# A change to a kernel

A Trainium2 kernel in Tile. Each change is traced through the code before it is run; then its result is given, and at the end why.

## The inputs

From the reference program:

~~~python
D_MODEL = 2048
BATCH = 1
SEQ = 256
DEPTH = 2
CHUNK = 64
Q_BLOCK = 128
N_A_LAYERS = DEPTH // 2
N_B_LAYERS = DEPTH - N_A_LAYERS
EPS = 1e-6
GLA_HEADS = 4
GLA_QK_DIM = D_MODEL // 2
GLA_V_DIM = D_MODEL
GLA_DK = GLA_QK_DIM // GLA_HEADS
GLA_DV = GLA_V_DIM // GLA_HEADS
GLA_GATE_RANK = 16
GLA_GATE_TAU = 16.0
GLA_IN_DIM = 2 * GLA_QK_DIM + 2 * GLA_V_DIM + GLA_GATE_RANK
SB_HEADS = 16
SB_HEAD_DIM = D_MODEL // SB_HEADS
SB_KV_HEADS = 4
SB_GROUP = SB_HEADS // SB_KV_HEADS
SB_KV_DIM = SB_KV_HEADS * SB_HEAD_DIM
D_FF = 4 * D_MODEL
kernel_name = "yoco_gla_stickbreaking_hybrid"
_first_inputs = setup_inputs
_narrow_inputs = setup_inputs
_drawn_inputs = setup_inputs
def setup_inputs(seed: int = 0) -> dict:
    key = jax.random.key(seed)
    ks = jax.random.split(key, 16)
    def nrm(k, shape, fan_in):
        return jax.random.normal(k, shape, jnp.float32) * (fan_in ** -0.5)
    def gain(k, shape):
        return 1.0 + 0.01 * jax.random.normal(k, shape, jnp.float32)
    return {
        "x": jax.random.normal(ks[0], (BATCH, SEQ, D_MODEL), jnp.float32),
        "norm1_g": gain(ks[1], (DEPTH, D_MODEL)),
        "norm2_g": gain(ks[2], (DEPTH, D_MODEL)),
        "gla_w_in": nrm(ks[3], (N_A_LAYERS, D_MODEL, GLA_IN_DIM), D_MODEL),
        "gla_w_gate_up": nrm(ks[4], (N_A_LAYERS, GLA_GATE_RANK, GLA_QK_DIM), GLA_GATE_RANK),
        "gla_b_gate": 0.1 * jax.random.normal(ks[5], (N_A_LAYERS, GLA_QK_DIM), jnp.float32),
        "gla_head_g": gain(ks[6], (N_A_LAYERS, GLA_DV)),
        "gla_w_out": nrm(ks[7], (N_A_LAYERS, GLA_V_DIM, D_MODEL), GLA_V_DIM),
        "kv_norm_g": gain(ks[8], (D_MODEL,)),
        "kv_w": nrm(ks[9], (D_MODEL, 2 * SB_KV_DIM), D_MODEL),
        "sb_w_q": nrm(ks[10], (N_B_LAYERS, D_MODEL, SB_HEADS * SB_HEAD_DIM), D_MODEL),
        "sb_w_out": nrm(ks[11], (N_B_LAYERS, SB_HEADS * SB_HEAD_DIM, D_MODEL), SB_HEADS * SB_HEAD_DIM),
        "mlp_w_up": nrm(ks[12], (DEPTH, D_MODEL, D_FF), D_MODEL),
        "mlp_w_down": nrm(ks[13], (DEPTH, D_FF, D_MODEL), D_FF),
        "final_g": gain(ks[14], (D_MODEL,)),
    }
def setup_inputs(seed=0):
    import zlib
    import numpy as np
    out = dict(_first_inputs(seed))
    spreads = {}
    factors = {'norm1_g': 4.491, 'norm2_g': 5.073, 'gla_head_g': 8.0, 'kv_norm_g': 8.0, 'final_g': 5.561}
    for name, (base, spread) in spreads.items():
        noise = np.random.default_rng([zlib.crc32(name.encode()), seed]).standard_normal(out[name].shape)
        drawn = base * np.exp(spread * noise) if base else spread * noise
        out[name] = __import__('jax').numpy.asarray(drawn.astype(out[name].dtype))
    for name, factor in factors.items():
        out[name] = (out[name] * factor).astype(out[name].dtype)
    return out
def setup_inputs(seed=0):
    out = dict(_narrow_inputs(seed))
    wider = {'norm2_g': 4.46, 'gla_head_g': 4.25, 'kv_norm_g': 9.81, 'final_g': 6.28}
    for name, times in wider.items():
        mean = out[name].mean()
        out[name] = (mean + times * (out[name] - mean)).astype(out[name].dtype)
    return out
def setup_inputs(seed=0):
    import zlib
    import numpy as np
    out = dict(_drawn_inputs(seed))
    spreads = {}
    factors = {}
    for name, (base, spread) in spreads.items():
        noise = np.random.default_rng([zlib.crc32(name.encode()), seed]).standard_normal(out[name].shape)
        drawn = base * np.exp(spread * noise) if base else spread * noise
        out[name] = __import__('jax').numpy.asarray(drawn.astype(out[name].dtype))
    for name, factor in factors.items():
        out[name] = (out[name] * factor).astype(out[name].dtype)
    return out
~~~

## The kernel

This version passes the check below.

~~~python
import math
from contextlib import ExitStack
import concourse.bass as bass
import concourse.tile as tile
from concourse import mybir
from concourse._compat import with_exitstack
F32 = mybir.dt.float32
F32R = mybir.dt.float32r
U32 = mybir.dt.uint32
AF = mybir.ActivationFunctionType
ALU = mybir.AluOpType
AX = mybir.AxisListType
P = 128
D = 2048
KT = D // P
T = 256
NT = T // P
FF = 8192
NQ = FF // D
CH = 512
NCH = D // CH
EPS = 1e-6
GLA_H = 4
DK = 256
DV = 512
TAU = 16.0
LEVELS = (64, 32, 16, 8, 4, 2, 1)
KVH = 4
GRP = 4
HD = 128
@with_exitstack
def yoco_kernel(ctx: ExitStack, tc: tile.TileContext, a: dict):
    nc = tc.nc
    V, S, PE = nc.vector, nc.scalar, nc.tensor
    S.preload_act_table_set("natural_log_exp_and_others")
    const = ctx.enter_context(tc.tile_pool(name="const", bufs=1))
    actp = ctx.enter_context(tc.tile_pool(name="actp", bufs=2))
    wraw = ctx.enter_context(tc.tile_pool(name="wraw", bufs=3))
    wsp = ctx.enter_context(tc.tile_pool(name="wsp", bufs=3))
    tmp = ctx.enter_context(tc.tile_pool(name="tmp", bufs=12))
    half = ctx.enter_context(tc.tile_pool(name="half", bufs=4))
    stat = ctx.enter_context(tc.tile_pool(name="stat", bufs=3))
    psB = ctx.enter_context(tc.tile_pool(name="psB", bufs=2, space=bass.MemoryType.PSUM))
    psA = ctx.enter_context(tc.tile_pool(name="psA", bufs=4, space=bass.MemoryType.PSUM))
    psM = ctx.enter_context(tc.tile_pool(name="psM", bufs=2, space=bass.MemoryType.PSUM))
    def t512(name, dt=F32):
        return tmp.tile([P, 512], dt, tag="t512", name=name)
    def t256(name):
        return half.tile([P, T], F32, tag="t256", name=name)
    def psm(name):
        return psM.tile([P, 512], F32, tag="psM", name=name)
    def act_tile(name, pool=None):
        return (pool or actp).tile([P, KT, 2 * T], F32R, tag="act", name=name)
    pending = []
    given = [0]
    def pump(n=1):
        for _ in range(n):
            while pending:
                try:
                    next(pending[0])
                    break
                except StopIteration:
                    pending.pop(0)
    def drain(n=None):
        while pending and (n is None or given[0] - len(pending) < n):
            pump()
    def give(gen):
        given[0] += 1
        pending.append(gen)
    def out_order(w):
        return [w[c, i] for c in (0, 1) for i in range(3)] + [w[c, 3] for c in (0, 1)] + \
            [w[c, i] for c in (2, 3) for i in range(4)]
    def mlp_order(up, down):
        r = []
        for q in range(NQ):
            r += [up[q * KT + f] for f in range(KT)]
            r += [down[q, c, i] for c in range(NCH) for i in range(4)]
        return r
    plan = []
    for hd in range(GLA_H):
        plan += [a["w_q"][2 * hd], a["w_q"][2 * hd + 1], a["w_k"][2 * hd], a["w_k"][2 * hd + 1]]
        if hd == 0:
            plan.append(a["w_a"])
        plan += [a["w_v"][hd, i] for i in range(4)] + [a["w_r"][hd, i] for i in range(4)]
    plan += out_order(a["w_out"])
    plan += mlp_order(a["w_up0"], a["w_down0"])
    plan += [a["w_sk"][n] for n in range(KVH)] + [a["w_sv"][0, i] for i in range(4)]
    plan += [a["w_sq"][f] for f in range(KT)]
    plan += out_order(a["w_so"])
    plan += mlp_order(a["w_up1"], a["w_down1"])
    state = {"n": 0, "raw": None, "place": None}
    ready = []
    def prefetch():
        i = state["n"]
        if i == 2 * len(plan):
            return
        state["n"] += 1
        if i % 2 == 0:
            raw = wraw.tile([P, 2048], F32, tag="raw", name="raw")
            if i < 4:
                for j in range(2):
                    nc.sync.dma_start(raw[:, j * 1024:(j + 1) * 1024], plan[i // 2][:, j * 1024:(j + 1) * 1024])
            else:
                nc.sync.dma_start(raw, plan[i // 2])
            state["raw"] = raw
        part = state["raw"][:, (i % 2) * 1024:(i % 2 + 1) * 1024]
        if state["place"] is None:
            wh = wsp.tile([P, 1024], F32R, tag="wh", name="wh")
            wl = wsp.tile([P, 1024], F32R, tag="wl", name="wl")
        else:
            wh, wl = state["place"].pop(0)
        S.copy(wh, part)
        V.tensor_tensor(wl, part, wh.bitcast(F32), op=ALU.subtract)
        ready.append((wh, wl))
    def next_half():
        while len(ready) < 3:
            n = len(ready)
            prefetch()
            if len(ready) == n:
                break
        return ready.pop(0)
    def unit_t(act, name, steps=1):
        ps = psB.tile([P, 512], F32, tag="psB", name=name)
        for kt in range(KT):
            if kt % 8 == 0:
                wh, wl = next_half()
            o = (kt % 8) * P
            first, last = kt == 0, kt == KT - 1
            def high():
                PE.matmul(ps, wh[:, o:o + P], act[:, kt, :], start=first, stop=last)
            def low():
                PE.matmul(ps[:, 0:T], wl[:, o:o + P], act[:, kt, 0:T], start=False, stop=False)
            if first:
                high()
                low()
            else:
                low()
                high()
            if kt % 8 == 7:
                pump(steps)
        return ps
    def joined(ps, out, rows=P):
        lo = t256("lo")
        S.copy(lo[0:rows], ps[0:rows, T:2 * T])
        V.tensor_tensor(out, ps[0:rows, 0:T], lo[0:rows], op=ALU.add)
    def banks(name):
        return [psA.tile([P, 512], F32, tag="psA", name=f"{name}{t}") for t in range(NT)]
    def half_n(pss, act, kt0, part, tiles=range(NT)):
        wh, wl = part
        for k in range(2):
            kt = kt0 + k
            o = k * CH
            for t in tiles:
                xh = act[:, kt, t * P:(t + 1) * P]
                xl = act[:, kt, T + t * P:T + (t + 1) * P]
                PE.matmul(pss[t], xh, wh[:, o:o + CH], start=kt == 0, stop=False)
                PE.matmul(pss[t], xl, wh[:, o:o + CH], start=False, stop=False)
                PE.matmul(pss[t], xh, wl[:, o:o + CH], start=False, stop=kt == KT - 1)
    def unit_n(pss, act, kg, steps=1):
        for i in range(2):
            half_n(pss, act, 4 * kg + 2 * i, next_half())
            pump(steps)
    def chunk_n(act, name):
        pss = banks(name)
        for kg in range(4):
            unit_n(pss, act, kg)
        return pss
    def rsqrt(u, out):
        n = u.shape[1]
        y = stat.tile([P, n], F32, tag=f"rs_y{n}", name="rs_y")
        z = stat.tile([P, n], F32, tag=f"rs_z{n}", name="rs_z")
        S.activation(y, u, AF.Ln)
        S.activation(y, y, AF.Exp, scale=-0.5)
        V.tensor_tensor(z, y, y, op=ALU.mult)
        V.tensor_tensor(z, z, u, op=ALU.mult)
        V.tensor_scalar(z, z, -0.5, 1.5, op0=ALU.mult, op1=ALU.add)
        V.tensor_tensor(out, y, z, op=ALU.mult)
    ident = const.tile([P, P], F32, name="ident")
    ones = const.tile([P, P], F32, name="ones")
    upper = const.tile([P, P], F32, name="upper")
    sbias = const.tile([P, P], F32, name="sbias")
    gains = const.tile([P, 5, KT], F32, name="gains")
    bgate = const.tile([P, 8], F32, name="bgate")
    gla = ExitStack()
    glap = gla.enter_context(tc.tile_pool(name="glap", bufs=1))
    lmask = glap.tile([P, len(LEVELS) * 64], F32, name="lmask")
    wgate = glap.tile([16, 1024], F32, name="wgate")
    headg = glap.tile([P, DV], F32, name="headg")
    scanm = glap.tile([P, 2 * T], F32, name="scanm")
    alow = glap.tile([16, T], F32, name="alow")
    def g512(kind, bufs, name):
        return glap.tile([P, 512], F32, tag=kind, name=name, bufs=bufs)
    h = const.tile([P, NT, D], F32, name="h")
    G_N1A, G_N2A, G_KV, G_N1B, G_N2B = range(5)
    nc.scalar.dma_start(gains, a["gains"])
    xg = act_tile("xg")
    xr = actp.tile([P, KT, T], F32, tag="act", name="xr")
    for j in range(4):
        nc.scalar.dma_start(xr[:, 4 * j:4 * j + 4], a["xT"][:, 4 * j:4 * j + 4])
    def split_in(kt):
        g = gains[:, G_N1A, kt:kt + 1]
        hi = xg[:, kt, 0:T]
        if kt % 4 == 1:
            V.tensor_scalar(hi, xr[:, kt], g, None, op0=ALU.mult)
        elif kt % 4 == 3:
            nc.gpsimd.tensor_scalar(hi, xr[:, kt], g, None, op0=ALU.mult)
        else:
            S.activation(hi, xr[:, kt], AF.Copy, scale=g)
        V.scalar_tensor_tensor(xg[:, kt, T:2 * T], xr[:, kt], g, hi.bitcast(F32), op0=ALU.mult, op1=ALU.subtract)
    prefetch()
    for kt in range(8):
        split_in(kt)
    prefetch()
    for kt in range(8, KT):
        split_in(kt)
    for t in range(NT):
        nc.scalar.dma_start(h[:, t], a["x"][t * P:(t + 1) * P])
    V.memset(ones, 1.0)
    V.memset(scanm, 1.0)
    V.memset(scanm.rearrange("p (a t) -> p a t", t=P)[:, :, 0:1], 0.0)
    nc.gpsimd.dma_start(ident, a["ident"])
    nc.gpsimd.dma_start(wgate, a["w_gate"])
    nc.gpsimd.dma_start(bgate, a["b_gate"])
    nc.gpsimd.dma_start(lmask, a["lmask"])
    nc.gpsimd.dma_start(headg, a["head_g"].partition_broadcast(P))
    nc.gpsimd.dma_start(upper, a["upper"])
    nc.gpsimd.dma_start(sbias, a["sbias"])
    def squares(ssq, c, tiles=range(NT)):
        for t in tiles:
            junk = t512("junk")
            S.activation(junk, h[:, t, c * CH:(c + 1) * CH], AF.Square, accum_out=ssq[:, t, c:c + 1])
    def rstd_of(ssq, out, n=NT):
        u = stat.tile([P, n], F32, tag=f"u{n}", name="u")
        V.reduce_sum(u, ssq, axis=AX.X)
        V.tensor_scalar(u, u, 1.0 / D, EPS, op0=ALU.mult, op1=ALU.add)
        rsqrt(u, out)
    def spread(col, out, scale):
        ps = psm("spread")
        for t in range(NT):
            dg = half.tile([P, P], F32, tag="dg", name="dg", bufs=2)
            V.tensor_scalar(dg, ident, col[:, t:t + 1], scale, op0=ALU.mult, op1=ALU.mult)
            PE.matmul(ps[:, t * P:(t + 1) * P], ones, dg, start=t == 0, stop=t == NT - 1,
                      skip_group_check=True)
        V.tensor_copy(out, ps[:, 0:T])
    def feed(c, targets):
        for j2 in range(2):
            ps = psm("tr")
            for j in range(2):
                f = c * 4 + j2 * 2 + j
                for t in range(NT):
                    PE.transpose(ps[:, j * T + t * P:j * T + (t + 1) * P], h[:, t, f * P:(f + 1) * P], ident)
            for j in range(2):
                f = c * 4 + j2 * 2 + j
                src = ps[:, j * T:(j + 1) * T]
                for act, gi in targets:
                    g = gains[:, gi, f:f + 1]
                    S.activation(act[:, f, 0:T], src, AF.Copy, scale=g)
                    V.scalar_tensor_tensor(act[:, f, T:2 * T], src, g, act[:, f, 0:T].bitcast(F32),
                                           op0=ALU.mult, op1=ALU.subtract)
    rstd0 = stat.tile([P, NT], F32, tag="rstd", name="rstd0")
    nrstd0 = stat.tile([P, NT], F32, tag="nrstd", name="nrstd0")
    rq2 = stat.tile([P, NT], F32, tag="rq2", name="rq2")
    rbc0 = const.tile([P, T], F32, tag="rbc", name="rbc0")
    def first_rstd():
        ssq0 = stat.tile([P, NT, NCH], F32, tag="ssq", name="ssq0")
        for c in range(NCH):
            squares(ssq0, c)
            yield
        rstd_of(ssq0, rstd0)
        V.tensor_tensor(rq2, rstd0, rstd0, op=ALU.mult)
        V.tensor_scalar(nrstd0, rstd0, -1.0, None, op0=ALU.mult)
        yield
        spread(rstd0, rbc0, 1.0)
    oT = act_tile("oT")
    def scores(hd, qT, kT, st, sx):
        cum = g512("cum", 2, "cum")
        ab = t512("ab")
        mn = t512("mn")
        psg = psm("gate")
        for f in range(2):
            ft = 2 * hd + f
            PE.matmul(psg[:, f * T:(f + 1) * T], wgate[:, ft * P:(ft + 1) * P], alow,
                      start=f == 0, stop=f == 1, skip_group_check=True)
        for f in range(2):
            ft = 2 * hd + f
            sl = slice(f * T, (f + 1) * T)
            S.activation(ab[:, sl], psg[:, sl], AF.Abs, bias=bgate[:, ft:ft + 1])
            V.tensor_scalar(mn[:, sl], psg[:, sl], bgate[:, ft:ft + 1], 0.0, op0=ALU.add, op1=ALU.min)
        yield
        S.activation(ab, ab, AF.Exp, scale=-1.0)
        S.activation(ab, ab, AF.Ln, bias=1.0)
        V.tensor_tensor(mn, mn, ab, op=ALU.subtract)
        yield
        V.tensor_tensor_scan(cum, scanm, mn, 0.0, op0=ALU.mult, op1=ALU.add)
        yield
        cumv = cum.rearrange("p (f t) -> p f t", f=2)
        e = t512("e0").rearrange("p (f t) -> p f t", f=2)
        V.tensor_tensor(e[:, :, 0:P], cumv[:, :, P - 1:P].broadcast_to([P, 2, P]), cumv[:, :, 0:P], op=ALU.subtract)
        V.tensor_copy(e[:, :, P:T], cumv[:, :, P:T])
        S.activation(e, e, AF.Exp, scale=1.0 / TAU)
        V.tensor_tensor(e[:, :, 0:P], e[:, :, 0:P], kT[:, :, 0:P], op=ALU.mult)
        V.tensor_tensor(e[:, :, P:T], e[:, :, P:T], qT[:, :, P:T], op=ALU.mult)
        yield
        psx = psm("cross")
        for i in range(3):
            for f in range(2):
                if i < 2:
                    lhs, rhs = kT[:, f, i * P:(i + 1) * P], qT[:, f, i * P:(i + 1) * P]
                else:
                    lhs, rhs = e[:, f, 0:P], e[:, f, P:T]
                PE.matmul(psx[:, i * P:(i + 1) * P], lhs, rhs, start=i == 0 and f == 0, stop=i == 2 and f == 1,
                          skip_group_check=True)
        for t in range(NT):
            V.tensor_tensor(st[t], psx[:, t * P:(t + 1) * P], ident, op=ALU.mult)
        S.copy(sx, psx[:, 2 * P:3 * P])
        yield
        for lv, s in enumerate(LEVELS):
            if lv % 4 == 0:
                ps = psm("lev").rearrange("p (l t c) -> p l t c", l=4, t=NT)
            n = min(4, len(LEVELS) - lv // 4 * 4)
            e = t512("e")
            ev = e.rearrange("p (a w s) -> p a w s", w=2, s=s)
            cv = cum.rearrange("p (a w s) -> p a w s", w=2, s=s)
            qv = qT.rearrange("p f t -> p (f t)").rearrange("p (a w s) -> p a w s", w=2, s=s)
            kv = kT.rearrange("p f t -> p (f t)").rearrange("p (a w s) -> p a w s", w=2, s=s)
            ref = cv[:, :, 0, s - 1:s].broadcast_to([P, 256 // s, s])
            V.tensor_tensor(ev[:, :, 0], ref, cv[:, :, 0], op=ALU.subtract)
            V.tensor_tensor(ev[:, :, 1], cv[:, :, 1], ref, op=ALU.subtract)
            S.activation(e, e, AF.Exp, scale=1.0 / TAU)
            V.tensor_tensor(ev[:, :, 0], ev[:, :, 0], kv[:, :, 0], op=ALU.mult)
            V.tensor_tensor(ev[:, :, 1], ev[:, :, 1], qv[:, :, 1], op=ALU.mult)
            for t in range(NT):
                for f in range(2):
                    et = e[:, f * T + t * P:f * T + (t + 1) * P]
                    PE.matmul(ps[:, lv % 4, t], et, et.rearrange("p (a w s) -> p a w s", w=2, s=s)[:, :, 1],
                              start=lv % 4 == 0 and t == 0 and f == 0, stop=lv % 4 == n - 1 and t == 1 and f == 1,
                              skip_group_check=True)
            yield
            if lv % 4 == n - 1:
                for l in range(n):
                    r = LEVELS[lv - n + 1 + l]
                    m = lmask[:, (lv - n + 1 + l) * 64:(lv - n + 2 + l) * 64].bitcast(U32)
                    for t in range(NT):
                        V.copy_predicated(st[t].rearrange("p (a w s) -> p a w s", w=2, s=r)[:, :, 1],
                                          m.rearrange("p (a s) -> p a s", s=r),
                                          ps[:, l, t].rearrange("p (a s) -> p a s", s=r))
                yield
    def outputs(hd, st, sx, vv, gs):
        for t in range(NT):
            po = psm("o")
            if t == 0:
                PE.matmul(po, st[0], vv[0], start=True, stop=True)
            else:
                PE.matmul(po, sx, vv[0], start=True, stop=False)
                PE.matmul(po, st[1], vv[1], start=False, stop=True)
            junk = t512("junk")
            so = stat.tile([P, 1], F32, tag="so", name="so")
            S.activation(junk, po, AF.Square, accum_out=so)
            yield
            V.tensor_scalar(so, so, rstd0[:, t:t + 1], 1.0 / DV, op0=ALU.mult, op1=ALU.mult)
            V.tensor_scalar(so, so, rstd0[:, t:t + 1], EPS, op0=ALU.mult, op1=ALU.add)
            fo = stat.tile([P, 1], F32, tag="fo", name="fo")
            rsqrt(so, fo)
            V.tensor_tensor(fo, fo, rstd0[:, t:t + 1], op=ALU.mult)
            V.scalar_tensor_tensor(gs[t], po, fo, gs[t], op0=ALU.mult, op1=ALU.mult)
            yield
        for j2 in range(2):
            ps = psm("otr")
            for j in range(2):
                for t in range(NT):
                    c = (j2 * 2 + j) * P
                    PE.transpose(ps[:, j * T + t * P:j * T + (t + 1) * P], gs[t][:, c:c + P], ident)
            f = hd * 4 + j2 * 2
            pv = ps.rearrange("p (j t) -> p j t", j=2)
            S.copy(oT[:, f:f + 2, 0:T], pv)
            V.tensor_tensor(oT[:, f:f + 2, T:2 * T], pv, oT[:, f:f + 2, 0:T].bitcast(F32), op=ALU.subtract)
            yield
    give(first_rstd())
    for hd in range(GLA_H):
        qT = g512("qk", 4, "qT").rearrange("p (f t) -> p f t", f=2)
        kT = g512("qk", 4, "kT").rearrange("p (f t) -> p f t", f=2)
        for dst in (qT, kT):
            for f in range(2):
                joined(unit_t(xg, "qk"), dst[:, f])
        if hd == 0:
            ps = unit_t(xg, "alow")
            drain()
            araw = t256("araw")
            joined(ps, araw[0:16], rows=16)
            V.tensor_tensor(alow, araw[0:16], rbc0[0:16], op=ALU.mult)
        st = [half.tile([P, P], F32, tag=f"st{t}", name=f"st{t}", bufs=2) for t in range(NT)]
        sx = half.tile([P, P], F32, tag="sx", name="sx", bufs=2)
        give(scores(hd, qT, kT, st, sx))
        ps = chunk_n(xg, "v")
        vv = [g512("vv", 2, f"v{t}") for t in range(NT)]
        for t in range(NT):
            V.tensor_scalar(vv[t], ps[t], rq2[:, t:t + 1], DK ** -0.5, op0=ALU.mult, op1=ALU.mult)
        ps = chunk_n(xg, "r")
        gs = [g512("gs", 3, f"gs{t}") for t in range(NT)]
        for t in range(NT):
            m = t512("m")
            l = t512("l")
            S.activation(m, ps[t], AF.Relu, scale=nrstd0[:, t:t + 1])
            S.activation(l, ps[t], AF.Abs, scale=rstd0[:, t:t + 1])
            S.activation(l, l, AF.Exp, scale=-1.0)
            S.activation(l, l, AF.Ln, bias=1.0)
            V.tensor_tensor(l, l, m, op=ALU.add)
            S.activation(l, l, AF.Exp, scale=-1.0)
            V.scalar_tensor_tensor(gs[t], ps[t], rstd0[:, t:t + 1], headg, op0=ALU.mult, op1=ALU.mult)
            V.tensor_tensor(gs[t], gs[t], l, op=ALU.mult)
        give(outputs(hd, st, sx, vv, gs))
    def out_proj(act, targets, ssq):
        def finish(c, ps):
            for t in range(NT):
                hc = h[:, t, c * CH:(c + 1) * CH]
                V.tensor_tensor(hc, ps[t], hc, op=ALU.add)
            feed(c, targets)
            squares(ssq, c)
        first = [banks("op") for _ in range(2)]
        for pss in first:
            for kg in range(3):
                drain(given[0] - 3 + kg)
                unit_n(pss, act, kg, 2)
        drain()
        for c, pss in enumerate(first):
            unit_n(pss, act, 3)
            finish(c, pss)
        for c in range(2, NCH):
            finish(c, chunk_n(act, "op"))
    def mlp(act, rstd2, ssq, after, last=None):
        for q in range(NQ):
            hT = act_tile("hT", actc if q % 2 else actp)
            for f in range(KT):
                ps = unit_t(act, "up")
                s = t256("s")
                joined(ps, s)
                y = t256("y")
                V.scalar_tensor_tensor(y, s, 0.0, s, op0=ALU.max, op1=ALU.mult)
                S.copy(hT[:, f, 0:T], y)
                V.tensor_tensor(hT[:, f, T:2 * T], y, hT[:, f, 0:T].bitcast(F32), op=ALU.subtract)
            for c in range(NCH):
                if q == NQ - 1 and c == NCH - 1 and last is not None:
                    last(hT)
                    return
                ps = chunk_n(hT, "dn")
                for t in range(NT):
                    hc = h[:, t, c * CH:(c + 1) * CH]
                    V.scalar_tensor_tensor(hc, ps[t], rstd2[:, t:t + 1], hc, op0=ALU.mult, op1=ALU.add)
                if q == NQ - 1:
                    squares(ssq, c)
                    after(c)
    def stats(name):
        return stat.tile([P, NT, NCH], F32, tag="ssq", name=name)
    def squared_rstd(ssq, name):
        r = stat.tile([P, NT], F32, tag="rstd", name=name)
        rstd_of(ssq, r)
        r2 = stat.tile([P, NT], F32, tag="rstd2", name=name + "2")
        V.tensor_tensor(r2, r, r, op=ALU.mult)
        return r, r2
    ssq = stats("ssq1")
    xm = act_tile("xm")
    out_proj(oT, [(xm, G_N2A)], ssq)
    _, r2 = squared_rstd(ssq, "rstd1")
    gla.close()
    actc = ctx.enter_context(tc.tile_pool(name="actc", bufs=1))
    ssq = stats("ssq2")
    holder = {}
    def feed_attention(c):
        if c == 0:
            holder["kv"] = act_tile("xkv")
            holder["q"] = act_tile("xq")
        feed(c, [(holder["kv"], G_KV), (holder["q"], G_N1B)])
    mlp(xm, r2, ssq, feed_attention)
    xkv, xq = holder["kv"], holder["q"]
    rstd, _ = squared_rstd(ssq, "rstd2")
    rbc = const.tile([P, T], F32, tag="rbc", name="rbc1")
    spread(rstd, rbc, HD ** -0.5)
    kTs = []
    for n in range(KVH):
        kn = const.tile([P, T], F32, name=f"kn{n}")
        joined(unit_t(xkv, "sk"), kn)
        kTs.append(kn)
    ps = chunk_n(xkv, "sv")
    vs = [const.tile([P, 512], F32, name=f"vs{t}") for t in range(NT)]
    for t in range(NT):
        V.tensor_scalar(vs[t], ps[t], rstd[:, t:t + 1], None, op0=ALU.mult)
    oT2 = act_tile("oT2", actc)
    bias4 = sbias.rearrange("p (o t) -> p o t", o=1).broadcast_to([P, GRP, P])
    def sticks(n, qs):
        for qt in range(NT):
            ws = []
            prev = None
            for kt in range(qt, -1, -1):
                pz = psm("z")
                PE.matmul(pz, kTs[n][:, kt * P:(kt + 1) * P], qs[qt], start=True, stop=True)
                rk = rstd[:, kt:kt + 1]
                z = t512("z")
                if kt == qt:
                    V.scalar_tensor_tensor(z.rearrange("p (g t) -> p g t", g=GRP),
                                           pz.rearrange("p (g t) -> p g t", g=GRP), rk, bias4,
                                           op0=ALU.mult, op1=ALU.add)
                else:
                    S.activation(z, pz, AF.Copy, scale=rk)
                yield
                ab = t512("ab")
                sp = t512("sp")
                S.activation(ab, z, AF.Abs)
                S.activation(ab, ab, AF.Exp, scale=-1.0)
                S.activation(ab, ab, AF.Ln, bias=1.0)
                S.activation(sp, z, AF.Relu)
                V.tensor_tensor(sp, sp, ab, op=ALU.add)
                yield
                pt = psm("tail")
                PE.matmul(pt, upper, sp, start=True, stop=prev is None)
                if prev is not None:
                    PE.matmul(pt, ones, prev, start=False, stop=True)
                V.tensor_tensor(z, z, pt, op=ALU.subtract)
                S.activation(z, z, AF.Exp)
                ws.append((kt, z))
                prev = sp
                yield
            po = psm("ao")
            for i, (kt, w) in enumerate(ws):
                PE.matmul(po, vs[kt][:, n * HD:(n + 1) * HD], w, start=i == 0, stop=i == len(ws) - 1)
            pv = po.rearrange("p (g t) -> p g t", g=GRP)
            dst = oT2[:, n * GRP:(n + 1) * GRP, qt * P:(qt + 1) * P]
            S.copy(dst, pv)
            V.tensor_tensor(oT2[:, n * GRP:(n + 1) * GRP, T + qt * P:T + (qt + 1) * P], pv, dst.bitcast(F32),
                            op=ALU.subtract)
            yield
    for n in range(KVH):
        qs = [t512(f"q{t}") for t in range(NT)]
        for g in range(GRP):
            ps = unit_t(xq, "sq", 2)
            s = t256("s")
            joined(ps, s)
            for t in range(NT):
                V.tensor_tensor(qs[t][:, g * P:(g + 1) * P], s[:, t * P:(t + 1) * P],
                                rbc[:, t * P:(t + 1) * P], op=ALU.mult)
        give(sticks(n, qs))
    ssq = stats("ssq3")
    xm2 = act_tile("xm2")
    out_proj(oT2, [(xm2, G_N2B)], ssq)
    _, r2 = squared_rstd(ssq, "rstd3")
    ssq = stats("ssq4")
    def scale_out(c):
        if c == 0:
            fg = actp.tile([P, D], F32, tag="act", name="fg")
            nc.gpsimd.dma_start(fg, a["final_g"].partition_broadcast(P))
            holder["fg"] = fg
        for t in range(NT):
            hc = h[:, t, c * CH:(c + 1) * CH]
            V.tensor_tensor(hc, hc, holder["fg"][:, c * CH:(c + 1) * CH], op=ALU.mult)
    mlp(xm2, r2, ssq, scale_out)
    rstd, _ = squared_rstd(ssq, "rstd4")
    for c in range(NCH):
        for t in range(NT):
            hc = h[:, t, c * CH:(c + 1) * CH]
            if t == 0:
                V.tensor_scalar(hc, hc, rstd[:, t:t + 1], None, op0=ALU.mult)
            else:
                S.activation(hc, hc, AF.Copy, scale=rstd[:, t:t + 1])
            nc.sync.dma_start(a["out"][t * P:(t + 1) * P, c * CH:(c + 1) * CH], hc)
def _stationary(w):
    import numpy as np
    k, f = w.shape
    return np.ascontiguousarray(
        w.reshape(k // P, P, f // P, P).transpose(2, 1, 0, 3).reshape(f // P, P, k)
    )
def _moving(w):
    import numpy as np
    k, f = w.shape
    return np.ascontiguousarray(
        w.reshape(k // 512, 4, P, f // CH, CH).transpose(3, 0, 2, 1, 4).reshape(f // CH, k // 512, P, 4 * CH)
    )
def _lay_out(i):
    import numpy as np
    r = {}
    x = np.ascontiguousarray(i["x"][0])
    r["x"] = x
    r["xT"] = np.ascontiguousarray(x.T.reshape(KT, P, T).transpose(1, 0, 2))
    w_in = i["gla_w_in"][0]
    r["w_q"] = _stationary(w_in[:, 0:1024])
    r["w_k"] = _stationary(w_in[:, 1024:2048])
    r["w_v"] = _moving(w_in[:, 2048:4096])
    r["w_r"] = _moving(w_in[:, 4096:6144])
    wide = np.zeros((D, P), np.float32)
    wide[:, 0:16] = w_in[:, 6144:6160]
    r["w_a"] = _stationary(wide)[0]
    r["w_gate"] = np.ascontiguousarray(i["gla_w_gate_up"][0])
    r["b_gate"] = np.ascontiguousarray(i["gla_b_gate"][0].reshape(8, P).T)
    r["head_g"] = np.ascontiguousarray(i["gla_head_g"][0])
    r["w_out"] = _moving(i["gla_w_out"][0])
    r["w_sk"] = _stationary(i["kv_w"][:, 0:512])
    r["w_sv"] = _moving(i["kv_w"][:, 512:1024])
    r["w_sq"] = _stationary(i["sb_w_q"][0])
    r["w_so"] = _moving(i["sb_w_out"][0])
    for n in range(2):
        r[f"w_up{n}"] = _stationary(i["mlp_w_up"][n])
        r[f"w_down{n}"] = np.stack([_moving(i["mlp_w_down"][n][q * D:(q + 1) * D]) for q in range(NQ)])
    g = [i["norm1_g"][0], i["norm2_g"][0], i["kv_norm_g"], i["norm1_g"][1], i["norm2_g"][1]]
    r["gains"] = np.ascontiguousarray(np.stack(g).reshape(5, KT, P).transpose(2, 0, 1))
    r["final_g"] = np.ascontiguousarray(i["final_g"])
    r["ident"] = np.eye(P, dtype=np.float32)
    at = np.arange(P)
    j, q = at[:, None], at[None, :]
    r["upper"] = (j >= q).astype(np.float32)
    r["sbias"] = np.where(j < q, 0.0, -1e30).astype(np.float32)
    lm = []
    for s in LEVELS:
        second = at[at // s % 2 == 1][None, :]
        lm.append((j // (2 * s) == second // (2 * s)) & (j // s % 2 == 0))
    r["lmask"] = np.concatenate(lm, 1).astype(np.float32)
    return r
def kernel(**inputs):
    import numpy as np
    import concourse.bacc as bacc
    from concourse.bass_utils import run_bass_kernel_spmd
    nc = bacc.Bacc("TRN2", target_bir_lowering=False, num_devices=1)
    arrays, args = {}, {}
    for name, arr in _lay_out({k: np.asarray(v) for k, v in inputs.items()}).items():
        arrays[f"in_{name}"] = arr
        args[name] = nc.dram_tensor(f"in_{name}", arr.shape, mybir.dt.from_np(arr.dtype), kind="ExternalInput").ap()
    args["out"] = nc.dram_tensor("out_0", (T, D), F32, kind="ExternalOutput").ap()
    with tile.TileContext(nc) as tc:
        yoco_kernel(tc, args)
    r = run_bass_kernel_spmd(nc, [arrays], core_ids=[0])
    return r.results[0]["out_0"].reshape(1, T, D)
~~~

## The check

Each version is built for the chip and then run in the instruction-level simulator with its race detector on. The run must end, and the outputs must be finite and agree with the reference within bounds. A version can fail by a data race, a semaphore race, a deadlock, NaN or inf, wrong values, a read of memory that it has not written, or a refusal by the build. The simulator fills memory that was never written with NaN and refuses most reads of bytes that still belong to an earlier tile. Tile gives a tile its slot at its first write; tiles of one tag take their slots in the order in which the code first writes them, while other ready work may be reordered; a deadlock over slots is found when the kernel is built.

## Change 1, to the kernel above

~~~diff
--- before.py
+++ after.py
@@ -6,6 +6,7 @@
 from concourse._compat import with_exitstack
 F32 = mybir.dt.float32
 F32R = mybir.dt.float32r
+U8 = mybir.dt.uint8
 U32 = mybir.dt.uint32
 AF = mybir.ActivationFunctionType
 ALU = mybir.AluOpType
@@ -78,39 +79,46 @@
         return r
     plan = []
     for hd in range(GLA_H):
-        plan += [a["w_q"][2 * hd], a["w_q"][2 * hd + 1], a["w_k"][2 * hd], a["w_k"][2 * hd + 1]]
+        qk = [a["w_q"][2 * hd], a["w_q"][2 * hd + 1], a["w_k"][2 * hd], a["w_k"][2 * hd + 1]]
         if hd == 0:
-            plan.append(a["w_a"])
-        plan += [a["w_v"][hd, i] for i in range(4)] + [a["w_r"][hd, i] for i in range(4)]
+            plan += [w[hd, i] for i in range(4) for w in (a["w_v"], a["w_r"])] + qk + [a["w_a"]]
+        else:
+            plan += qk + [w[hd, i] for w in (a["w_v"], a["w_r"]) for i in range(4)]
     plan += out_order(a["w_out"])
     plan += mlp_order(a["w_up0"], a["w_down0"])
     plan += [a["w_sk"][n] for n in range(KVH)] + [a["w_sv"][0, i] for i in range(4)]
     plan += [a["w_sq"][f] for f in range(KT)]
     plan += out_order(a["w_so"])
     plan += mlp_order(a["w_up1"], a["w_down1"])
-    state = {"n": 0, "raw": None, "place": None}
+    state = {"n": 0}
     ready = []
+    before, between = {}, {}
     def prefetch():
         i = state["n"]
         if i == 2 * len(plan):
             return
         state["n"] += 1
         if i % 2 == 0:
+            for todo in before.pop(i // 2, []):
+                todo()
             raw = wraw.tile([P, 2048], F32, tag="raw", name="raw")
-            if i < 4:
-                for j in range(2):
-                    nc.sync.dma_start(raw[:, j * 1024:(j + 1) * 1024], plan[i // 2][:, j * 1024:(j + 1) * 1024])
-            else:
-                nc.sync.dma_start(raw, plan[i // 2])
+            for lo, hi in ((0, 512), (512, 1024), (1024, 2048)) if i == 0 else ((0, 2048),):
+                nc.sync.dma_start(raw[:, lo:hi], plan[i // 2][:, lo:hi])
+                for todo in between.pop((i, hi), []):
+                    todo()
             state["raw"] = raw
         part = state["raw"][:, (i % 2) * 1024:(i % 2 + 1) * 1024]
-        if state["place"] is None:
+        last = i - 2 * len(plan) + 8
+        if last < 0:
             wh = wsp.tile([P, 1024], F32R, tag="wh", name="wh")
             wl = wsp.tile([P, 1024], F32R, tag="wl", name="wl")
         else:
-            wh, wl = state["place"].pop(0)
-        S.copy(wh, part)
-        V.tensor_tensor(wl, part, wh.bitcast(F32), op=ALU.subtract)
+            if last == 0:
+                state["stay"] = [act_tile(n).rearrange("p k t -> p (k t)") for n in ("stay_h", "stay_l")]
+            wh, wl = [b[:, last * 1024:(last + 1) * 1024] for b in state["stay"]]
+        for lo, hi in ((0, 512), (512, 1024)) if i == 0 else ((0, 1024),):
+            S.copy(wh[:, lo:hi], part[:, lo:hi])
+            V.tensor_tensor(wl[:, lo:hi], part[:, lo:hi], wh[:, lo:hi].bitcast(F32), op=ALU.subtract)
         ready.append((wh, wl))
     def next_half():
         while len(ready) < 3:
@@ -177,7 +185,8 @@
         V.tensor_tensor(out, y, z, op=ALU.mult)
     ident = const.tile([P, P], F32, name="ident")
     ones = const.tile([P, P], F32, name="ones")
-    upper = const.tile([P, P], F32, name="upper")
+    ones_r = const.tile([P, P], F32R, name="ones_r")
+    upper = const.tile([P, P], F32R, name="upper")
     sbias = const.tile([P, P], F32, name="sbias")
     gains = const.tile([P, 5, KT], F32, name="gains")
     bgate = const.tile([P, 8], F32, name="bgate")
@@ -186,45 +195,47 @@
     lmask = glap.tile([P, len(LEVELS) * 64], F32, name="lmask")
     wgate = glap.tile([16, 1024], F32, name="wgate")
     headg = glap.tile([P, DV], F32, name="headg")
-    scanm = glap.tile([P, 2 * T], F32, name="scanm")
+    scanm = glap.tile([P, 2 * T], U8, name="scanm")
     alow = glap.tile([16, T], F32, name="alow")
     def g512(kind, bufs, name):
         return glap.tile([P, 512], F32, tag=kind, name=name, bufs=bufs)
     h = const.tile([P, NT, D], F32, name="h")
     G_N1A, G_N2A, G_KV, G_N1B, G_N2B = range(5)
-    nc.scalar.dma_start(gains, a["gains"])
     xg = act_tile("xg")
     xr = actp.tile([P, KT, T], F32, tag="act", name="xr")
-    for j in range(4):
-        nc.scalar.dma_start(xr[:, 4 * j:4 * j + 4], a["xT"][:, 4 * j:4 * j + 4])
-    def split_in(kt):
-        g = gains[:, G_N1A, kt:kt + 1]
-        hi = xg[:, kt, 0:T]
-        if kt % 4 == 1:
-            V.tensor_scalar(hi, xr[:, kt], g, None, op0=ALU.mult)
-        elif kt % 4 == 3:
-            nc.gpsimd.tensor_scalar(hi, xr[:, kt], g, None, op0=ALU.mult)
-        else:
-            S.activation(hi, xr[:, kt], AF.Copy, scale=g)
-        V.scalar_tensor_tensor(xg[:, kt, T:2 * T], xr[:, kt], g, hi.bitcast(F32), op0=ALU.mult, op1=ALU.subtract)
-    prefetch()
-    for kt in range(8):
-        split_in(kt)
-    prefetch()
-    for kt in range(8, KT):
-        split_in(kt)
-    for t in range(NT):
-        nc.scalar.dma_start(h[:, t], a["x"][t * P:(t + 1) * P])
+    def take_in(lo, hi):
+        nc.sync.dma_start(xr[:, lo:hi], a["xT"][:, lo:hi])
+        for kt in range(lo, hi):
+            g = gains[:, G_N1A, kt:kt + 1]
+            top = xg[:, kt, 0:T]
+            if kt < 4 and kt % 2:
+                V.tensor_scalar(top, xr[:, kt], g, None, op0=ALU.mult)
+            else:
+                S.activation(top, xr[:, kt], AF.Copy, scale=g)
+            V.scalar_tensor_tensor(xg[:, kt, T:2 * T], xr[:, kt], g, top.bitcast(F32), op0=ALU.mult, op1=ALU.subtract)
+    def constants():
+        nc.sync.dma_start(ident, a["ident"])
+        nc.sync.dma_start(wgate, a["w_gate"])
+        nc.sync.dma_start(bgate, a["b_gate"])
+        nc.sync.dma_start(headg, a["head_g"].partition_broadcast(P))
+        nc.sync.dma_start(lmask, a["lmask"])
+        nc.sync.dma_start(sbias, a["sbias"])
+        up = half.tile([P, P], F32, tag="dg", name="up", bufs=2)
+        nc.sync.dma_start(up, a["upper"])
+        V.tensor_copy(upper, up)
+        V.tensor_copy(ones_r, ones)
+    nc.sync.dma_start(gains, a["gains"])
     V.memset(ones, 1.0)
-    V.memset(scanm, 1.0)
-    V.memset(scanm.rearrange("p (a t) -> p a t", t=P)[:, :, 0:1], 0.0)
-    nc.gpsimd.dma_start(ident, a["ident"])
-    nc.gpsimd.dma_start(wgate, a["w_gate"])
-    nc.gpsimd.dma_start(bgate, a["b_gate"])
-    nc.gpsimd.dma_start(lmask, a["lmask"])
-    nc.gpsimd.dma_start(headg, a["head_g"].partition_broadcast(P))
-    nc.gpsimd.dma_start(upper, a["upper"])
-    nc.gpsimd.dma_start(sbias, a["sbias"])
+    V.memset(scanm, 1)
+    V.memset(scanm.rearrange("p (a t) -> p a t", t=P)[:, :, 0:1], 0)
+    before[0] = [lambda: take_in(0, 2)]
+    between[0, 512] = [lambda: take_in(2, 4)]
+    before[2] = [lambda: take_in(4, 8)]
+    before[3] = [lambda: take_in(8, 12)]
+    before[4] = [lambda: take_in(12, 16)]
+    before[5] = [lambda: nc.sync.dma_start(h[:, 0], a["x"][0:P])]
+    before[6] = [lambda: nc.sync.dma_start(h[:, 1], a["x"][P:2 * P])]
+    before[7] = [constants]
     def squares(ssq, c, tiles=range(NT)):
         for t in tiles:
             junk = t512("junk")
@@ -375,39 +386,54 @@
             S.copy(oT[:, f:f + 2, 0:T], pv)
             V.tensor_tensor(oT[:, f:f + 2, T:2 * T], pv, oT[:, f:f + 2, 0:T].bitcast(F32), op=ALU.subtract)
             yield
-    give(first_rstd())
-    for hd in range(GLA_H):
+    def values(pss):
+        vv = [g512("vv", 3, f"v{t}") for t in range(NT)]
+        for t in range(NT):
+            V.tensor_scalar(vv[t], pss[t], rq2[:, t:t + 1], DK ** -0.5, op0=ALU.mult, op1=ALU.mult)
+        return vv
+    def gates(pss):
+        gs = [g512("gs", 4, f"gs{t}") for t in range(NT)]
+        for t in range(NT):
+            m = t512("m")
+            l = t512("l")
+            S.activation(m, pss[t], AF.Relu, scale=nrstd0[:, t:t + 1])
+            S.activation(l, pss[t], AF.Abs, scale=rstd0[:, t:t + 1])
+            S.activation(l, l, AF.Exp, scale=-1.0)
+            S.activation(l, l, AF.Ln, bias=1.0)
+            V.tensor_tensor(l, l, m, op=ALU.add)
+            S.activation(l, l, AF.Exp, scale=-1.0)
+            V.scalar_tensor_tensor(gs[t], pss[t], rstd0[:, t:t + 1], headg, op0=ALU.mult, op1=ALU.mult)
+            V.tensor_tensor(gs[t], gs[t], l, op=ALU.mult)
+        return gs
+    def queries_keys():
         qT = g512("qk", 4, "qT").rearrange("p (f t) -> p f t", f=2)
         kT = g512("qk", 4, "kT").rearrange("p (f t) -> p f t", f=2)
         for dst in (qT, kT):
             for f in range(2):
                 joined(unit_t(xg, "qk"), dst[:, f])
-        if hd == 0:
-            ps = unit_t(xg, "alow")
-            drain()
-            araw = t256("araw")
-            joined(ps, araw[0:16], rows=16)
-            V.tensor_tensor(alow, araw[0:16], rbc0[0:16], op=ALU.mult)
+        return qT, kT
+    give(first_rstd())
+    for hd in range(GLA_H):
         st = [half.tile([P, P], F32, tag=f"st{t}", name=f"st{t}", bufs=2) for t in range(NT)]
         sx = half.tile([P, P], F32, tag="sx", name="sx", bufs=2)
-        give(scores(hd, qT, kT, st, sx))
-        ps = chunk_n(xg, "v")
-        vv = [g512("vv", 2, f"v{t}") for t in range(NT)]
-        for t in range(NT):
-            V.tensor_scalar(vv[t], ps[t], rq2[:, t:t + 1], DK ** -0.5, op0=ALU.mult, op1=ALU.mult)
-        ps = chunk_n(xg, "r")
-        gs = [g512("gs", 3, f"gs{t}") for t in range(NT)]
-        for t in range(NT):
-            m = t512("m")
-            l = t512("l")
-            S.activation(m, ps[t], AF.Relu, scale=nrstd0[:, t:t + 1])
-            S.activation(l, ps[t], AF.Abs, scale=rstd0[:, t:t + 1])
-            S.activation(l, l, AF.Exp, scale=-1.0)
-            S.activation(l, l, AF.Ln, bias=1.0)
-            V.tensor_tensor(l, l, m, op=ALU.add)
-            S.activation(l, l, AF.Exp, scale=-1.0)
-            V.scalar_tensor_tensor(gs[t], ps[t], rstd0[:, t:t + 1], headg, op0=ALU.mult, op1=ALU.mult)
-            V.tensor_tensor(gs[t], gs[t], l, op=ALU.mult)
+        if hd == 0:
+            pv, pr = banks("v"), banks("r")
+            for kg in range(4):
+                unit_n(pv, xg, kg)
+                unit_n(pr, xg, kg)
+            drain()
+            vv = values(pv)
+            gs = gates(pr)
+            qT, kT = queries_keys()
+            araw = t256("araw")
+            joined(unit_t(xg, "alow"), araw[0:16], rows=16)
+            V.tensor_tensor(alow, araw[0:16], rbc0[0:16], op=ALU.mult)
+            give(scores(hd, qT, kT, st, sx))
+        else:
+            qT, kT = queries_keys()
+            give(scores(hd, qT, kT, st, sx))
+            vv = values(chunk_n(xg, "v"))
+            gs = gates(chunk_n(xg, "r"))
         give(outputs(hd, st, sx, vv, gs))
     def out_proj(act, targets, ssq):
         def finish(c, ps):
@@ -475,13 +501,14 @@
     rstd, _ = squared_rstd(ssq, "rstd2")
     rbc = const.tile([P, T], F32, tag="rbc", name="rbc1")
     spread(rstd, rbc, HD ** -0.5)
+    kvs = const.tile([P, 2048], F32, tag="kvs", name="kvs")
     kTs = []
     for n in range(KVH):
-        kn = const.tile([P, T], F32, name=f"kn{n}")
+        kn = kvs[:, n * T:(n + 1) * T]
         joined(unit_t(xkv, "sk"), kn)
         kTs.append(kn)
     ps = chunk_n(xkv, "sv")
-    vs = [const.tile([P, 512], F32, name=f"vs{t}") for t in range(NT)]
+    vs = [kvs[:, 1024 + t * 512:1536 + t * 512] for t in range(NT)]
     for t in range(NT):
         V.tensor_scalar(vs[t], ps[t], rstd[:, t:t + 1], None, op0=ALU.mult)
     oT2 = act_tile("oT2", actc)
@@ -509,15 +536,20 @@
                 S.activation(ab, ab, AF.Ln, bias=1.0)
                 S.activation(sp, z, AF.Relu)
                 V.tensor_tensor(sp, sp, ab, op=ALU.add)
+                hi, lo = t512("sp_h", F32R), t512("sp_l", F32R)
+                S.copy(hi, sp)
+                V.tensor_tensor(lo, sp, hi.bitcast(F32), op=ALU.subtract)
                 yield
                 pt = psm("tail")
-                PE.matmul(pt, upper, sp, start=True, stop=prev is None)
+                PE.matmul(pt, upper, hi, start=True, stop=False)
+                PE.matmul(pt, upper, lo, start=False, stop=prev is None)
                 if prev is not None:
-                    PE.matmul(pt, ones, prev, start=False, stop=True)
+                    PE.matmul(pt, ones_r, prev[0], start=False, stop=False)
+                    PE.matmul(pt, ones_r, prev[1], start=False, stop=True)
                 V.tensor_tensor(z, z, pt, op=ALU.subtract)
                 S.activation(z, z, AF.Exp)
                 ws.append((kt, z))
-                prev = sp
+                prev = hi, lo
                 yield
             po = psm("ao")
             for i, (kt, w) in enumerate(ws):
@@ -543,24 +575,34 @@
     out_proj(oT2, [(xm2, G_N2B)], ssq)
     _, r2 = squared_rstd(ssq, "rstd3")
     ssq = stats("ssq4")
-    def scale_out(c):
+    def scale_out(c, tiles=range(NT)):
         if c == 0:
-            fg = actp.tile([P, D], F32, tag="act", name="fg")
-            nc.gpsimd.dma_start(fg, a["final_g"].partition_broadcast(P))
+            fg = const.tile([P, D], F32, tag="kvs", name="fg")
+            nc.sync.dma_start(fg, a["final_g"].partition_broadcast(P))
             holder["fg"] = fg
-        for t in range(NT):
+        for t in tiles:
             hc = h[:, t, c * CH:(c + 1) * CH]
             V.tensor_tensor(hc, hc, holder["fg"][:, c * CH:(c + 1) * CH], op=ALU.mult)
-    mlp(xm2, r2, ssq, scale_out)
-    rstd, _ = squared_rstd(ssq, "rstd4")
-    for c in range(NCH):
+    def last(hT):
+        pss = banks("dn")
+        parts = [next_half() for _ in range(8)]
         for t in range(NT):
-            hc = h[:, t, c * CH:(c + 1) * CH]
-            if t == 0:
-                V.tensor_scalar(hc, hc, rstd[:, t:t + 1], None, op0=ALU.mult)
-            else:
-                S.activation(hc, hc, AF.Copy, scale=rstd[:, t:t + 1])
-            nc.sync.dma_start(a["out"][t * P:(t + 1) * P, c * CH:(c + 1) * CH], hc)
+            for i, part in enumerate(parts):
+                half_n(pss, hT, 2 * i, part, (t,))
+            hc = h[:, t, 3 * CH:4 * CH]
+            V.scalar_tensor_tensor(hc, pss[t], r2[:, t:t + 1], hc, op0=ALU.mult, op1=ALU.add)
+            squares(ssq, 3, (t,))
+            scale_out(3, (t,))
+            rt = stat.tile([P, 1], F32, tag="rlast", name="rlast")
+            rstd_of(ssq[:, t, :], rt, 1)
+            for c in range(NCH):
+                hc = h[:, t, c * CH:(c + 1) * CH]
+                if c % 4 != 2:
+                    V.tensor_scalar(hc, hc, rt, None, op0=ALU.mult)
+                else:
+                    S.activation(hc, hc, AF.Copy, scale=rt)
+                nc.sync.dma_start(a["out"][t * P:(t + 1) * P, c * CH:(c + 1) * CH], hc)
+    mlp(xm2, r2, ssq, scale_out, last)
 def _stationary(w):
     import numpy as np
     k, f = w.shape
~~~

### Trace

1. The diff, hunk by hunk.
- `U8` is added.
- `plan`: head 0 becomes v0, r0, v1, r1, ..., v3, r3, then four q/k units, then `w_a`. Other heads keep q, k, v, r.
- `prefetch`: `before` and `between` hooks; the first transfer in three pieces; the last eight halves go to `stay_h`/`stay_l` (tag `act`).
- `ones_r` is new, `upper` becomes F32R, `scanm` becomes U8.
- Startup: the loads of `xT`, `h` and the constants move into hooks run by `prefetch`. Both explicit `prefetch()` calls go.
- `values`, `gates`, `queries_keys`: `vv` 2 to 3 buffers, `gs` 3 to 4. Head 0 runs v and r first, on all four `psA` banks.
- `kvs` merges `kn*` and `vs*`; `fg` later takes that tag.
- `sticks`: `sp` is split into `hi`/`lo`, with F32R matmuls.
- `last` replaces the final chunk and the scaling loop.

2. Head 0 weight order. Consumption is `unit_n(pv, xg, kg)` then `unit_n(pr, xg, kg)`, two halves each, so halves 0,1 = v0, 2,3 = r0, 4,5 = v1. The plan has the same order, then q, q, k, k, `w_a`, matching `queries_keys()` and `unit_t(xg, "alow")`. The order agrees.

3. When do the hooks run? Only inside `prefetch`, reached only from `next_half`, which fills `ready` to 3. Call 1 runs i=0,1,2; call n afterwards runs i=n+1. `before[2]` is i=4, at call 3; `before[3]` is i=6, call 5; `before[4]` is i=8, call 7; `before[5]` is i=10, call 9; `before[6]` is i=12, call 11; `before[7]` is i=14, call 13.

4. Is `xg` written before its matmuls? Calls 1 and 2 (v0) use kt 0..3; call 1 ran `take_in(0, 2)` and, through `between[0, 512]`, `take_in(2, 4)`. v1 is calls 5,6 with kt 4..7, written at call 3. v2 is calls 9,10 with kt 8..11, written at call 5. v3 is calls 13,14 with kt 12..15, written at call 7. `gains` is loaded before the loop. All `xg` reads follow their writes.

5. Is `h` written before its reads? Its writers are `before[5] = [lambda: nc.sync.dma_start(h[:, 0], ...)]` at call 9 and `before[6]` at call 11. Its first reader is `first_rstd`, registered by `give(first_rstd())` just before the head loop. `squares(ssq0, c)` there does `S.activation(junk, h[:, t, c * CH:(c + 1) * CH], AF.Square, ...)` for t=0,1.
Pumping happens in `unit_n`: `half_n(...)`, then `pump(steps)` with `steps=1`. In head 0 the calls are `unit_n(pv, xg, kg)` and `unit_n(pr, xg, kg)`, with no steps argument. So after call 1, pump 1 runs `next(pending[0])` and emits the squares of c=0 on both row tiles. No line has yet written any byte of `h`.

6. Could a guard delay this? `pump` tests only `pending`, which holds the generator. `drain()` comes after the kg loop and merely finishes what is left. Pumps 2, 3 and 4 emit c=1, 2, 3 after calls 2, 3 and 4; the first `h` load is emitted at call 9. Dependencies follow the traced order, so the later DMA becomes a write after these reads and nothing makes the reads wait for it. In the earlier code both `h` loads stood before `give`, so this ordering is lost by the move.

7. The rest of the generator. Pump 5 forms `rstd0`, `rq2`, `nrstd0` from that `ssq0`. Pump 6 runs `spread`, whose `V.tensor_scalar(dg, ident, ...)` reads `ident`. Its load is in `constants`, at call 13. That is a second unwritten read. `ones` is memset before the loop and is sound. By call 13 the generator is exhausted, so no later pump repeats the work with loaded data.

8. Space, per partition. const: 5×512 + 320 + 32 + 16384 + 1024 + 8192 = 28512. actp 65536, wraw, wsp and tmp 24576 each, half 8192. glap: 1792 + 4096 + 2048 + 512 + 1024 + 4096 + 8192 + 6144 + 8192 = 36096, above the 32768 of `actc` that follows it. Sum 212064, plus `stat`. The `stat` tags are 14 with three buffers each: 336 bytes unpadded, 1344 if each is rounded to 32.
That gives 212400 or 213408. The Trainium skill's SBUF page gives about 208 KiB usable (212992 exactly), stated as approximate. The margin is +592 or −416, so a build refusal for space stays possible and is not settled by the printed lines.

9. PSUM for head 0: `pv` and `pr` are 2+2 tiles over `psA` bufs=4, one bank each. psB 2 + psA 4 + psM 2 = 8 banks, as before. Each tile has one accumulation group, started at kt=0.

10. `sticks`: `upper` and `ones_r` are F32R copies of 0/1 data; `hi` and `lo` are F32R. The group starts with `upper, hi` and stops on `upper, lo` or on `prev[1]`. Two extra `t512` slots per step in a ring of 12: for qt=1 the live set is at most two q tiles, first z, hi, lo, second z, ab, sp, hi, lo, plus two q tiles of the next head, which is 12. It fits.

11. `stay`: eight halves of 1024 fill 8192 columns in each tile, equal to 16×512. They are first written during q=3, c=2, when `xm2` has served its last `unit_t` and the q=3 `hT` lives in `actc`, so both `act` slots can free. `fg` takes `kvs` after attention has finished with it.

12. `last`: `rt` is formed after `squares(ssq, 3, (t,))` and from `ssq[:, t, :]`; chunks 0..2 of both row tiles were scaled earlier by `scale_out`. The row-tile order is consistent.

13. Weighing: the read of `h` in step 5 is certain in the traced program and comes at the first pump; `ident` follows at the sixth. Space is the only rival that would be met earlier, and its count straddles an approximate limit. The forecast is a read of memory never written.

Verdict before the run: it reads memory that it has not written, or goes out of bounds (chance of passing: 4 in 100).

### Result

The version was refused by the build.

~~~text
ValueError: Not enough space for pool "glap" with 35.25 kb per partition, max_allocated=0 in MemoryType.SB. There was 34.6875 kb per partition left
  Pool allocated at kernel.py:194
  line 668, in kernel: yoco_kernel(tc, args)
~~~

## Trying a fix

Step 8 counts the 36096 bytes of `glap`, the message's 35.25 kb; the 34.6875 kb left are 35520, so 576 are missing. The fourth `gs` buffer costs 2048, and three suffice. Steps 5 to 7 name the unwritten reads of `h` and `ident`, cured by queueing `first_rstd` behind `constants`.

~~~diff
--- before.py
+++ after.py
@@ -236,5 +236,5 @@
     before[5] = [lambda: nc.sync.dma_start(h[:, 0], a["x"][0:P])]
     before[6] = [lambda: nc.sync.dma_start(h[:, 1], a["x"][P:2 * P])]
-    before[7] = [constants]
+    before[7] = [constants, lambda: give(first_rstd())]
     def squares(ssq, c, tiles=range(NT)):
         for t in tiles:
@@ -393,5 +393,5 @@
         return vv
     def gates(pss):
-        gs = [g512("gs", 4, f"gs{t}") for t in range(NT)]
+        gs = [g512("gs", 3, f"gs{t}") for t in range(NT)]
         for t in range(NT):
             m = t512("m")
@@ -413,5 +413,4 @@
                 joined(unit_t(xg, "qk"), dst[:, f])
         return qT, kT
-    give(first_rstd())
     for hd in range(GLA_H):
         st = [half.tile([P, P], F32, tag=f"st{t}", name=f"st{t}", bufs=2) for t in range(NT)]
~~~

`glap` falls to 34048 bytes, 1472 under the room. When `gates` of head 1 runs, 24 pumps have emitted all of head 0's `outputs`, so three `gs` slots close no cycle. The generator now starts after both `h` loads and `ident`; `drain()` finishes it before `values`. Risks left: `values` of head 1 precedes the last `vv` reads of head 0, which needs reordering, and the U8 `scanm` is untried. Chance of passing: 80 in 100.

The patched version passed the check.

The run confirms that the version builds, fits and gives right values, and that the U8 `scanm` and the reordering for head 1's `vv` hold in the check; it was not run on a chip. The patch cures both faults. It gives up the change's fourth `gs` buffer, and it moves the squares from the halves of v0 and r0, where `h` had not been loaded, to those of v3 and r3. No run tested one hunk alone, so the generator's move is argued from order only.

## Why change 1 failed

All pools open at once must fit in one partition, padding included. The rule is the build's; the rough limit of 208 KiB is from the Trainium skill's SBUF page. Before the change `glap` took 33536 bytes, and neither `ones_r` nor the tags `u1` and `rlast` existed, which left 2688 bytes to spare. The two raised rings add 4096 bytes, and the U8 `scanm` returns 1536.

The second fault has its own rule: dependencies follow the traced order, so a load written after a read cannot feed it. The old code had both `h` loads and the `ident` load ahead of `give(first_rstd())`.

On a chip. The build refuses this version, so no program exists and nothing reaches a chip.

The trace in hindsight. Step 8 found the right pool total and then left it open: "a build refusal for space stays possible and is not settled". Its two margins were +592 unpadded and −416 padded. Tile pads SBUF tiles to 32 bytes per partition, so only −416 applied, and a negative margin is a refusal. The real shortage was 160 bytes larger, which the printed lines do not explain.

Step 13 then ranked the read of `h` first, although a build that fails for space never reaches a read, and although that step called space the rival that "would be met earlier".

Steps 5 to 7 named a second fault that follows from the traced order, but no run met it, since the build stopped first. The patched version does not have it.

To carry over. When a change adds tiles, tags or buffers in a nearly full SBUF, add every pool open at once in padded bytes, and treat a negative padded margin as a refusal that comes before any fault of the run. A small positive margin against an approximate limit settles nothing.
